# A change to a kernel

A Trainium2 kernel in raw Bass. Each change is traced through the code before it is run; then its result is given, and at the end why.

## The inputs

From the reference program:

~~~python
D_MODEL = 1024
BATCH = 1
SEQ = 512
DEPTH = 1
DEC_BATCH = 1
DEC_SEQ = 64
PAST_LEN = 512
CHUNK = 64
N_META = 16
RET_HEADS = 4
RET_DK = 64
RET_DV = 128
SWA_HEADS = 8
SWA_KV_HEADS = 2
SWA_HD = 64
WINDOW = 128
ROPE_THETA = 10000.0
N_GROUPS = 4
EXPERTS_PER_GROUP = 8
N_EXPERTS = N_GROUPS * EXPERTS_PER_GROUP
TOP_K_IN_GROUP = 2
EXPERT_FF = 256
EPS = 1e-6
NEG_INF = -1e30
RET_Q = RET_HEADS * RET_DK
RET_V = RET_HEADS * RET_DV
SWA_Q = SWA_HEADS * SWA_HD
SWA_KV = SWA_KV_HEADS * SWA_HD
MIX_WIDTH = RET_V + SWA_Q
IN_WIDTH = 2 * RET_Q + 2 * RET_V + SWA_Q + 2 * SWA_KV
SPLIT_POINTS = (RET_Q, 2 * RET_Q, 2 * RET_Q + RET_V, 2 * RET_Q + 2 * RET_V,
                2 * RET_Q + 2 * RET_V + SWA_Q, 2 * RET_Q + 2 * RET_V + SWA_Q + SWA_KV)
kernel_name = "hymba_retention_swa_hmoe_stream_step"
_drawn_inputs = setup_inputs
def setup_inputs(seed: int = 0) -> dict:
    key = jax.random.key(seed)
    ks = jax.random.split(key, 20)
    def nrm(k, shape, scale):
        return jax.random.normal(k, shape, jnp.float32) * scale
    return {
        "x_prompt": nrm(ks[0], (BATCH, SEQ, D_MODEL), 1.0),
        "x_sample": nrm(ks[1], (DEC_BATCH, DEC_SEQ, D_MODEL), 1.0),
        "cache_ret_state": nrm(ks[2], (DEPTH, DEC_BATCH, RET_HEADS, RET_DK, RET_DV), 0.1),
        "cache_swa_k": nrm(ks[3], (DEPTH, DEC_BATCH, WINDOW, SWA_KV_HEADS, SWA_HD), 1.0),
        "cache_swa_v": nrm(ks[4], (DEPTH, DEC_BATCH, WINDOW, SWA_KV_HEADS, SWA_HD), 1.0),
        "meta_tokens": nrm(ks[5], (N_META, D_MODEL), 1.0),
        "norm1_g": 1.0 + nrm(ks[6], (DEPTH, D_MODEL), 0.01),
        "w_in": nrm(ks[7], (DEPTH, D_MODEL, IN_WIDTH), D_MODEL ** -0.5),
        "q_norm_g": 1.0 + nrm(ks[8], (DEPTH, SWA_HD), 0.01),
        "k_norm_g": 1.0 + nrm(ks[9], (DEPTH, SWA_HD), 0.01),
        "ret_norm_g": 1.0 + nrm(ks[10], (DEPTH, RET_V), 0.01),
        "attn_sinks": nrm(ks[11], (DEPTH, SWA_HEADS), 0.5),
        "w_out": nrm(ks[12], (DEPTH, MIX_WIDTH, D_MODEL), MIX_WIDTH ** -0.5),
        "norm2_g": 1.0 + nrm(ks[13], (DEPTH, D_MODEL), 0.01),
        "w_group": nrm(ks[14], (DEPTH, D_MODEL, N_GROUPS), D_MODEL ** -0.5),
        "w_expert": nrm(ks[15], (DEPTH, D_MODEL, N_EXPERTS), D_MODEL ** -0.5),
        "w_gate": nrm(ks[16], (DEPTH, N_EXPERTS, D_MODEL, EXPERT_FF), D_MODEL ** -0.5),
        "w_up": nrm(ks[17], (DEPTH, N_EXPERTS, D_MODEL, EXPERT_FF), D_MODEL ** -0.5),
        "w_down": nrm(ks[18], (DEPTH, N_EXPERTS, EXPERT_FF, D_MODEL), EXPERT_FF ** -0.5),
    }
def setup_inputs(seed=0):
    import zlib
    import numpy as np
    out = dict(_drawn_inputs(seed))
    spreads = {}
    factors = {'norm1_g': 3.028,
     'q_norm_g': 8.0,
     'k_norm_g': 5.223,
     'ret_norm_g': 2.754,
     'attn_sinks': 8.0,
     'norm2_g': 3.124}
    for name, (base, spread) in spreads.items():
        noise = np.random.default_rng([zlib.crc32(name.encode()), seed]).standard_normal(out[name].shape)
        drawn = base * np.exp(spread * noise) if base else spread * noise
        out[name] = __import__('jax').numpy.asarray(drawn.astype(out[name].dtype))
    for name, factor in factors.items():
        out[name] = (out[name] * factor).astype(out[name].dtype)
    return out
~~~

## The kernel

This version passes the check below. Parts that the changes do not touch are left out, as marked.

~~~python
from contextlib import ExitStack
import numpy as np
import concourse.bass as bass
from concourse import mybir
ALU = mybir.AluOpType
ACT = mybir.ActivationFunctionType
F32 = mybir.dt.float32
F32R = mybir.dt.float32r
I32 = mybir.dt.int32
AX_X = mybir.AxisListType.X
P = 128
D = 1024
KD = D // P
SEQ, DEC, NMETA = 512, 64, 16
T_TOK = SEQ + DEC
T_ALL = T_TOK + NMETA
NT = 5
TAIL = 4
# ... lines 19 to 21 left out
QH, HD = 8, 64
# ... lines 23 to 26 left out
T_BOTH = T_TOK + DEC
NG, EPG = 4, 8
NE = NG * EPG
NPAIR = NE // 2
FF = 256
UNITS_A, UNITS_B = 10, 8
NUNIT = UNITS_A + UNITS_B
FIN_UNIT, OVER_UNIT, YTOK_UNIT, OH_UNIT = 12, 6, 6, 4
# ... lines 35 to 40 stand in the diff
EPS = 1e-6
NEG = -1e30
OFF = 65.0
FAR = 2047.0
C_RQK, C_RV, C_RG, C_SQ, C_SKV = 0, 512, 1024, 1536, 2048
CHUNKS = [(C_SKV, 256), (C_SQ, 512), (C_RQK, 512), (C_RV, 512), (C_RG, 512)]
SKV, SQ, RQK, RV, RG = range(5)
RING = 12
OUT_K = [4, 5, 6, 7, 0, 1, 2, 3]
ORDER = [TAIL, 0, 1, 2, 3]
# ... lines 51 to 72 left out
    at = {x: n for n, x in enumerate(lots)}
    before = [[] for _ in range(len(lots) + 8)]
    after = [[] for _ in range(len(lots) + 8)]
# ... lines 76 to 167 left out
def out_rows(t):
    return P if t < TAIL else DEC
def constants():
    p = np.arange(P)
    at, cols = {}, []
# ... lines 173 to 175 left out
        at[name] = (lo, lo + a.shape[1])
# ... lines 177 to 180 left out
    turn, engine = p % 4 + p % CAP // 32 * 4, p // 4 % 8
# ... lines 182 to 195 left out
    step = np.stack([p, np.where(p < DEC, p, p - DEC)], 0)[..., None] + 1.0
# ... lines 197 to 207 left out
def root_steps(eng, step, x, tmp, out=None):
# ... lines 209 to 221 left out
def stream_step(nc, consts, x_prompt, x_sample, cache_ret_state, cache_swa_k, cache_swa_v,
# ... lines 223 to 226 left out
    _, at = constants()
    NCONST = at["zeros"][0]
    hn_d = nc.dram_tensor("hn_d", [T_TOK, D], F32, kind="Internal").ap()
# ... lines 230 to 235 left out
    with ExitStack() as ctx:
        def sb(name, shape, dt=F32):
            return ctx.enter_context(nc.sbuf_tensor(name, shape, dt))
        def sem(name):
            return ctx.enter_context(nc.semaphore(name))
        cst = sb("cst", [P, NCONST])
        def const(name, rows=P):
            return cst[0:rows, at[name][0]:at[name][1]]
        ident, iota, slots = const("ident"), const("iota"), const("slots")
        cos_t = const("cos").rearrange("p (t d) -> p t d", t=NT)
# ... lines 246 to 251 stand in the diff
            pass
        sqT = sb("sqT", [P, DEEP, 4, P])
# ... lines 254 to 256 left out
        sb("x_rest", [P, NT * D - DEEP * (4 * P + 2 * KEYS + 4 * P) - 2 * NT * HD])
        g1T = sb("g1T", [P, KD])
        g2_both = sb("g2_both", [P, 2, KD])
# ... lines 260 to 271 left out
        ssq_qk = sb("ssq_qk", [P, NT * (QH + 2)])
# ... lines 273 to 282 left out
        def sba(name, shape, dt=F32):
            return attn.enter_context(nc.sbuf_tensor(name, shape, dt))
# ... lines 285 to 315 left out
        with nc.sbuf_tensor("w_raw", [P, RING, 512], F32) as w_raw:
# ... lines 317 to 329 left out
        with nc.sbuf_tensor("w_router", [P, KD, NG + NE], F32) as w_router:
            pass
        glu = sb("glu", [P, 2, FF])
        glu_flat = glu[:, :, :].rearrange("p a n -> p (a n)")
        with nc.sbuf_tensor("units_ahead_oh", [P, OH_UNIT, KD * FF], F32):
            with nc.sbuf_tensor("oh_last", [P, 2, NT, P], F32R) as oh_last:
                pass
        w_moe_a = sb("w_moe_a", [P, UNITS_A, KD * FF])
        with nc.sbuf_tensor("units_ahead", [P, FIN_UNIT - UNITS_A, KD * FF], F32):
            with nc.sbuf_tensor("y_last", [P, 2, 2, D], F32R) as y_last:
# ... lines 340 to 346 stand in the diff
        actv = sb("actv", [P, FF])
        actT = sb("actT", [P, 2, P])
        def gu_unit(p, e):
# ... lines 350 to 355 stand in the diff
        def dn_at(p, e):
            return w_moe_x[:, e, :] if p == 0 else units(6 * p + 2 + e, 1)[:, 0, :]
# ... lines 358 to 370 left out
        pair_dst = sb("pair_dst", [P, 2 * NT, 2 * NPAIR], F32R)
        wr_k = sb("wr_k", [P, 2, NT, 2])
        idx = sb("idx", [P, 2 * NPAIR], I32)
# ... lines 374 to 379 stand in the diff
        def y_tok(t, k):
            n = 2 * t + k
            return units(YTOK_UNIT + n // 2, 1)[:, 0, n % 2 * D:n % 2 * D + D]
        banks = ctx.enter_context(nc.psum_tensor("banks", [P, 8, 512], F32))
        acc2, sideA = banks[:, 0:2, :], banks[:, 2:8, :]
        acc, side = banks[:, 0:NT, :], banks[:, NT:8, :]
        side3 = side[:, 2, :]
        found = acc[:, NT - 1, :]
        c_in = sem("c_in")
        id_in = sem("id_in")
        x_in = [sem(f"x_in{t}") for t in range(NT)]
# ... lines 391 to 402 left out
        acc_done = sem("acc_done")
# ... lines 404 to 452 left out
        rows_clear = sem("rows_clear")
# ... lines 454 to 468 left out
        wr_ps = sem("wr_ps")
        wr_ev = sem("wr_ev")
        xg_in = [sem(f"xg_in{u}") for u in range(2)]
        xg_ps = sem("xg_ps")
# ... lines 473 to 479 left out
        y_ps = sem("y_ps")
        y_ev = sem("y_ev")
        y_out = [sem(f"y_out{u}") for u in range(2)]
# ... lines 483 to 486 left out
        L_xt = sem("L_xt")
# ... lines 488 to 493 left out
        L_y = sem("L_y")
        L_ye = sem("L_ye")
# ... lines 496 to 501 left out
        L_done = sem("L_done")
# ... lines 503 to 509 left out
        yl_hi = sem("yl_hi")
        yl_lo = sem("yl_lo")
        oh_fin = sem("oh_fin")
        fin_ps = sem("fin_ps")
        fin_out = sem("fin_out")
# ... lines 515 to 532 left out
        def _(sp):
            xp = x_prompt.rearrange("o (t p) d -> p (o t) d", p=P)
            def load_x(t):
                if t < TAIL:
                    sp.dma_start(x_sb[:, t, :], xp[:, t, :]).then_inc(x_in[t], 16)
                else:
                    sp.dma_start(x_sb[0:DEC, TAIL, :], x_sample.rearrange("o s d -> (o s) d")).then_inc(x_in[t], 16)
# ... lines 540 to 570 left out
            sp.dma_start(x_sb[DEC:DEC + NMETA, TAIL, :], meta_tokens).then_inc(x_in[TAIL], 16)
            sp.dma_start(g1T[:, :], norm1_g.rearrange("o (p k) -> p (o k)", k=KD)).then_inc(id_in, 16)
# ... lines 573 to 587 left out
            for i in range(2 * T_TOK // P):
                sp.dma_start(y_d[P * i:P * i + P, :], consts[:, NCONST:NCONST + D]).then_inc(y_zero, 16)
# ... lines 590 to 619 left out
            for p in range(4, LAST):
                sp.wait_ge(gu_ps, p - 2)
                load_gu(p)
                if p > 4:
                    sp.wait_ge(y_ps, p - 3)
                    load_dn(p - 1)
            sp.wait_ge(y_ps, LAST - 3)
            load_dn(LAST - 1)
            sp.wait_ge(gu_ps, LAST - 2)
            for half, landed in enumerate((first_half, gu_in[LAST % 4])):
                ks = slice(half * 4 * FF, half * 4 * FF + 4 * FF)
                for e in range(2):
                    for m, v in enumerate((gate_v, up_v)):
                        sp.dma_start(units(gu_unit(LAST, e) + m, 1)[:, 0, ks], v[2 * LAST + e][:, ks]
# ... lines 634 to 642 stand in the diff
                sp.wait_ge(y_ps, NPAIR)
                with sp.Fori(1, LEVELS) as lv:
                    with sp.Fori(0, NPAIR) as p:
                        it = (lv - 1) * NPAIR + p
                        sp.wait_ge(L_y, it + 1)
                        for e in range(2):
                            for m, v in enumerate((gate_v, up_v, down_v)):
                                sp.dma_start(units(OVER_UNIT + (2 * e + m if m < 2 else 4 + e), 1)[:, 0, :],
                                             v[bass.ds(p * 2 + e, 1)].rearrange("o p n -> p (o n)")
                                             ).then_inc(L_w, 16)
                sp.wait_ge(L_done, NPAIR * (LEVELS - 1) + 1)
            for u in range(2):
                sp.wait_ge(y_out[u], YOUT[u])
            for t in range(NT):
                n = out_rows(t)
                for k in range(2):
                    row0 = k * T_TOK + P * t
                    sp.dma_start(y_tok(t, k)[0:n, :], y_d[row0:row0 + n, :]).then_inc(yg_in[t], 16)
            yp = y_prompt.rearrange("o (t p) d -> p (o t) d", p=P)
            ys = y_sample.rearrange("o s d -> (o s) d")
# ... lines 663 to 671 stand in the diff
            def alone():
                pool.sem_inc(pool_pass, 1)
            pool.dma_start(g2_both[:, :, :], norm2_g).then_inc(g_in, 16)
# ... lines 675 to 679 left out
            def step(ins):
                ins.then_inc(root_step, 1)
                steps[0] += 1
                pool.wait_ge(root_step, steps[0])
# ... lines 684 to 691 left out
            def factors(c, t, b):
                cols = qk_cols(c, t) if t is not None else slice(NT * QH, NT * (QH + 2))
                n = cols.stop - cols.start
                pool.wait_ge(raw_sq_used, nth["sums", c, ORDER[-1] if t is None else t])
                step(nc.gpsimd.tensor_scalar(ms[:, 0:n], ssq_qk[:, cols], 1.0 / HD, EPS, ALU.mult, ALU.add))
                root_steps(nc.gpsimd, step, ms[:, 0:n], root[:, :, 0:n], rstd_qk[:, cols])
                pool.sem_inc(qk_root, 1)
            def ret_root(m, b):
                R = out_rows(RUNITS[m][0])
# ... lines 701 to 706 left out
            does = {"lo": low, "root": factors, "ro": ret_root}
            for kind, *args in STEPS:
# ... lines 709 to 715 stand in the diff
            def gather(p):
# ... lines 717 to 733 stand in the diff
                gather(p)
            pool.wait_ge(y_zero, 16 * (2 * T_TOK // P))
            for p in range(LAST - 1):
                if p + 4 < NPAIR:
                    gather(p + 4)
                scatter(p)
            pool.wait_ge(slots_ready, 1)
# ... lines 741 to 746 stand in the diff
                    with pool.Fori(0, NPAIR) as p:
                        it = (lv - 1) * NPAIR + p
                        pool.wait_ge(L_xt, it + 1)
                        alone()
                        nc.gpsimd.tensor_copy(idx_now[:, 0, :], idx[:, bass.ds(p, 1)]).then_inc(L_col, 1)
# ... lines 752 to 765 stand in the diff
        @block.tensor
        def _(pe):
# ... lines 768 to 772 left out
            def xT(t, half, b):
# ... lines 774 to 776 left out
                if half == 0:
                    pe.wait_ge(x_in[t], 16 if t < TAIL else 32)
                R = rows_of(t)
                xv = x_sb[0:R, t, :].rearrange("p (q k) -> p k q", k=KD)
# ... lines 781 to 785 left out
            def job(c, t, half, b):
# ... lines 787 to 805 left out
                for kk in range(4 * half, 4 * half + 4):
# ... lines 807 to 809 left out
                    cols = slice(256 * (kk % 2), 256 * (kk % 2) + 256) if c == SKV else slice(0, 512)
# ... lines 811 to 921 left out
            def meta_state(par, b):
                take(b)
                pe.wait_ge(acc_free, job_of(RV, TAIL) + 1)
                pe.wait_ge(posted, nth["post", RQK, TAIL])
# ... lines 926 to 1004 left out
            def find_rows(c, table, oh_rows, half=None):
                for j in range(2 * NT):
                    if half is not None and j % NT == 0:
                        pe.wait_ge(half, j // NT + 1)
                    l = mm(found[:, c:c + 2 * NPAIR], oh_rows[:, j, :], table[:, j, :], start=(j == 0),
                           stop=(j == 2 * NT - 1))
# ... lines 1011 to 1018 stand in the diff
            def gate_up(u, at_e, xu):
                for k in range(KD):
                    for e in range(2):
                        l = mm(acc[64 * e:64 * e + 64, u, :].rearrange("p (m f) -> p m f", m=2),
                               xgT[:, xu, k, 64 * e:64 * e + 64], units(at_e[e], 2)[:, :, k * FF:k * FF + FF],
                               start=(k == 0), stop=(k == KD - 1))
# ... lines 1025 to 1030 left out
            def down(mats):
                for n in range(2):
                    for j in range(2):
                        for e in range(2):
                            l = mm(acc[64 * e:64 * e + 64, 2 + n, :], actT[:, j, 64 * e:64 * e + 64],
                                   mats[e][:, j * D + n * 512:j * D + n * 512 + 512],
                                   start=(j == 0), stop=(j == 1))
                return l
            def rows_of_pair(p):
                u = p % 2
# ... lines 1041 to 1047 stand in the diff
                gate_up(p % 2, [gu_unit(p, e) for e in range(2)], p % 2).then_inc(gu_ps, 1)
            def act_T_of(p):
                pe.wait_ge(e_act, p + 1)
                act_T().then_inc(aT_ps, 1)
            def down_last(q):
# ... lines 1053 to 1063 stand in the diff
                            l = mm(acc[64 * e:64 * e + 64, 2 + n, :], actT[:, j, 64 * e:64 * e + 64],
                                   dn_at(p, e)[:, j * D + n * 512:j * D + n * 512 + 512],
                                   start=(j == 0), stop=(j == 1))
                    l.then_inc(y_ps, 1)
            def last_rows(i, q, first=False, final=False):
                R = out_rows(i)
                for n in range(2):
                    pe.wait_ge(yl_hi, 2 * q + n + 1)
                    pe.wait_ge(yl_lo, 2 * q + n + 1)
                    bank, cols = banks[0:R, FIN_BANKS[i] + n, :], slice(n * 512, n * 512 + 512)
                    mm(bank, oh_last[:, q, i, 0:R], y_last[:, q, 0, cols], start=first, stop=False)
                    l = mm(bank, oh_last[:, q, i, 0:R], y_last[:, q, 1, cols], start=False, stop=final)
                if final:
                    l.then_inc(fin_ps, 1)
            def down_of(p):
                pe.wait_ge(aT_ev, p + 1)
                pe.wait_ge(dn_in[p % 4], p // 4 * 32 + 32)
                if p:
                    pe.wait_ge(y_ev, p)
                down([dn_at(p, e) for e in range(2)]).then_inc(y_ps, 1)
            pe.wait_ge(idx_ready, 1)
            pe.wait_ge(wr_ready, 1)
# ... lines 1086 to 1092 stand in the diff
                for k in range(KD):
                    for e in range(2):
                        l = mm(acc[64 * e:64 * e + 64, 0, m * FF:m * FF + FF], xgT[:, 0, k, 64 * e:64 * e + 64],
                               units(gu_at(0, e, m), 1)[:, 0, k * FF:k * FF + FF], start=(k == 0), stop=(k == KD - 1))
# ... lines 1097 to 1101 left out
            for p in range(2, LAST):
# ... lines 1103 to 1105 left out
                down_of(p - 1)
            act_T_of(LAST - 1)
            down_last(0)
# ... lines 1109 to 1116 stand in the diff
                    pe.wait_ge(L_oh, lv)
                    find_rows(0, pair_dst, row_oh)
                    find_rows(32, pair_wr, row_oh.bitcast(F32)).then_inc(L_ips, 1)
# ... lines 1120 to 1126 stand in the diff
                        pe.wait_ge(L_act, it + 1)
                        act_T().then_inc(L_at, 1)
                        pe.wait_ge(L_ae, it + 1)
                        pe.wait_ge(L_ye, it + 1)
                        down([units(OVER_UNIT + 4 + e, 1)[:, 0, :] for e in range(2)]).then_inc(L_y, 1)
                pe.wait_ge(L_ye, NPAIR * (LEVELS - 1) + 1)
            def second_row(i):
                pe.wait_ge(yg_in[i], 32)
                for n in range(2):
                    mm(banks[:, FIN_BANKS[i] + n, :], ident, y_tok(i, 1)[:, n * 512:n * 512 + 512], start=False, stop=False)
            pe.wait_ge(xg_ev, NPAIR)
            for k in range(KD):
                if k == 0:
                    pe.wait_ge(first_half, first_half_in)
                if k == KD // 2:
                    pe.wait_ge(oh_fin, 1)
                    last_rows(0, 0, first=True)
                    pe.wait_ge(gu_in[LAST % 4], LAST // 4 * 64 + 64)
                for e in range(2):
                    l = mm(acc[64 * e:64 * e + 64, LAST % 2, :].rearrange("p (m f) -> p m f", m=2),
                           xgT[:, LAST % 2, k, 64 * e:64 * e + 64], units(gu_unit(LAST, e), 2)[:, :, k * FF:k * FF + FF],
                           start=(k == 0), stop=(k == KD - 1))
            l.then_inc(gu_ps, 1)
# ... lines 1150 to 1156 stand in the diff
                second_row(i)
                last_rows(i, 1, final=True)
            for i in (3, 4):
# ... lines 1160 to 1164 left out
        def _(act):
            af = nc.scalar.activation
            steps = [0]
            def step(ins):
                ins.then_inc(act_step, 1)
                steps[0] += 1
                act.wait_ge(act_step, steps[0])
# ... lines 1172 to 1179 left out
            def xT(t, half, b):
                R = rows_of(t)
                n = nth["xT", t, half]
                if half == 0:
                    act.wait_ge(x_in[t], 16 if t < TAIL else 32)
# ... lines 1185 to 1191 left out
                nc.scalar.copy(xT_hi[half][:, :, hi_cols(t)], part[:, half, :, 0:R]).then_inc(xt_hi, 1)
            def evict(c, t, b):
# ... lines 1194 to 1206 left out
                if both_parts(c, t):
                    act.wait_ge(posted, 1)
                    act.wait_ge(raw_sq_used, NT)
                    af(h_sq[0:DEC, :], acc2[DEC:2 * DEC, j % 2, :], ACT.Copy, scale=r1_up).then_inc(fold_lo, 1)
# ... lines 1211 to 1227 left out
            def gate_of(t, b):
# ... lines 1229 to 1231 left out
                if both_parts(RG, t):
                    act.wait_ge(raw_sq_used, 2 * NT)
                    af(tail_lo[0:DEC, :], acc2[DEC:2 * DEC, j % 2, :], ACT.Copy, scale=r1_up).then_inc(fold_lo, 1)
                    return
                af(gate[0:R, t, :], acc2[0:R, j % 2, :], ACT.Sigmoid, scale=rstd1[0:R, t:t + 1]).then_inc(gate_z, 1)
            def gate_sum(t, b):
                act.wait_ge(fold_sum, 1)
                af(tail_lo[0:DEC, :], gate[0:DEC, t, :], ACT.Sigmoid).then_inc(gate_z, 1)
            def high(e, b):
                s = e % RING
                act.wait_ge(raw_in[s], 16 * (e // RING + 1))
                nc.scalar.copy(w_hi[:, s, :], w_raw[:, s, :]).then_inc(hi_done, 1)
# ... lines 1244 to 1250 left out
            def keys_out(b):
                act.wait_ge(posted, NT)
                for out_p, out_s, rows_, old in ((k_prompt, k_sample, sk, ck), (v_prompt, v_sample, sv, cv)):
# ... lines 1254 to 1256 left out
                    act.dma_start(os[DEC:, :], rows_[0:DEC, TAIL, :]).then_inc(kv_out, 16)
                    act.dma_start(os[0:WINDOW - DEC, :], old[DEC:, :]).then_inc(kv_out, 16)
            def kT(t, b):
# ... lines 1260 to 1263 left out
                nc.scalar.copy(skT[:, P * t:P * t + R], sideA[:, b, 0:R]).then_inc(kT_ev, 1)
# ... lines 1265 to 1295 left out
            def value(i, b):
# ... lines 1297 to 1299 left out
                nc.scalar.copy(mix_hi[:, 2 * g + hh, P * t:P * t + R], sideA[:, b, 0:R]).then_inc(o_hi, 1)
# ... lines 1301 to 1308 left out
            def ret_T(m, b):
# ... lines 1310 to 1312 left out
                nc.scalar.copy(xT_hi_a[:, par:4:2, P * t:P * t + R], part_r[:, m % DEEP, :, 0:R]).then_inc(rm_hi, 1)
# ... lines 1314 to 1319 left out
            def square(n, t, b):
# ... lines 1321 to 1325 left out
                if n:
                    act.dma_start(hn_d[P * t:P * t + R, :], x_sb[0:R, t, :]).then_inc(hn_out, 16)
                af(xsq[0:R, :], x_sb[0:R, t, 512 * n:512 * n + 512], ACT.Square,
# ... lines 1329 to 1335 left out
                    does[kind](*args)
            act.wait_ge(r_exp, 1)
# ... lines 1338 to 1349 stand in the diff
                if p:
                    act.wait_ge(e_act, p)
                af(glu[:, 0, :], acc[:, p % 2, 0:FF], ACT.Sigmoid, scale=of).then_inc(e_exp, 1)
            act.wait_ge(wr_ev, 1)
# ... lines 1354 to 1364 stand in the diff
            with act.If(n_most > CAP):
                act.wait_ge(y_out[0], YOUT[0])
                act.wait_ge(y_out[1], YOUT[1])
                act.sem_inc(L_ye, 1)
                act.sem_inc(L_done, 1)
                with act.Fori(1, LEVELS) as lv:
                    with act.Fori(0, NPAIR) as p:
                        it = (lv - 1) * NPAIR + p
# ... lines 1373 to 1381 stand in the diff
        @block.vector
        def _(dve):
            tt = nc.vector.tensor_tensor
            ts = nc.vector.tensor_scalar
            stt = nc.vector.scalar_tensor_tensor
            red = nc.vector.tensor_reduce
            steps = [0]
            def step(ins):
                ins.then_inc(dve_step, 1)
                steps[0] += 1
                dve.wait_ge(dve_step, steps[0])
            step(nc.vector.memset(ssq[:, :], 1.0))
            dve.sem_inc(ssq_clear, 1)
            step(nc.vector.memset(ssq_qk[:, :], 1.0))
            step(nc.vector.memset(ssq2[:, :, :], 1.0))
            dve.sem_inc(ssq_clear, 1)
            def xT_low(n):
# ... lines 1399 to 1401 left out
                tt(xT_lo[half][:, :, P * t:P * t + R], part[:, half, :, 0:R],
                   xT_hi[half][:, :, hi_cols(t)].bitcast(F32), ALU.subtract).then_inc(xt_lo, 1)
# ... lines 1404 to 1439 left out
            def xT_end(b):
                xT_low(2 * NT)
                for half in range(2):
                    dve.wait_ge(xt_lo, 2 * NT)
                    nc.vector.tensor_copy(xT_hi[half][:, :, P * TAIL:P * TAIL + DEC],
                                          xT_lo[half][:, :, P * TAIL:P * TAIL + DEC].bitcast(F32)).then_inc(xt_lo, 1)
# ... lines 1446 to 1454 left out
            def sums(c, t, b):
                R, nh = (rows_of(t), 2) if c == SKV else (out_rows(t), QH)
                dve.wait_ge(raw_sq, nth["sums", c, t])
                red(ssq_qk[0:R, qk_cols(c, t)], h_sq[0:R, 0:nh * HD].rearrange("p (n d) -> p n d", n=nh), AX_X,
                    ALU.add).then_inc(raw_sq_used, 1)
# ... lines 1460 to 1501 left out
            def score(i, b):
# ... lines 1503 to 1516 left out
                tt(v[:, 6:8], sinks[0:R, h:h + 2], v[:, 2:4], ALU.add).then_inc(s_max, 1)
# ... lines 1518 to 1525 left out
            def value(i, b):
# ... lines 1527 to 1531 left out
                tt(lo, sideA[:, b, 0:R], mix_hi[:, 2 * g + hh, tok].bitcast(F32), ALU.subtract).then_inc(o_lo, 1)
# ... lines 1533 to 1547 left out
            def ret_out(m, b):
# ... lines 1549 to 1562 left out
                ts(ms_r[0:R, q, :], ssq[0:R, 0:2], 1.0 / RDV, EPS, ALU.mult, ALU.add).then_inc(ms_ready, 1)
            def gate_of(t, b):
                R = rows_of(t)
                j = job_of(RG, t)
                if both_parts(RG, t):
                    dve.wait_ge(fold_lo, 2)
                    stt(out=gate[0:DEC, t, :], in0=acc2[0:DEC, j % 2, :], scalar=rstd1[0:DEC, t:t + 1],
                        in1=tail_lo[0:DEC, :], op0=ALU.mult, op1=ALU.add).then_inc(fold_sum, 1)
# ... lines 1571 to 1574 left out
            def gate_sum(t, b):
                dve.wait_ge(gate_z, 1)
                tt(gate[0:DEC, t, :], gate[0:DEC, t, :], tail_lo[0:DEC, :], ALU.mult).then_inc(gate_ev, 1)
# ... lines 1578 to 1592 left out
            def ret_T(m, b):
# ... lines 1594 to 1604 left out
                tt(lo, part_r[:, q, :, 0:R], xT_hi_a[dst].bitcast(F32), ALU.subtract).then_inc(rm_lo, 1)
            def evict(c, t, b):
# ... lines 1607 to 1615 left out
                cols = slice(512 * (c - OUT0), 512 * (c - OUT0) + 512)
                dve.wait_ge(acc_done, j + 1)
                dve.wait_ge(x_in[t], 32 if t < TAIL else 48)
# ... lines 1619 to 1632 left out
            def logit(n, t, b):
# ... lines 1634 to 1640 left out
                else:
                    tt(logits[0:R, t, :], logits[0:R, t, :], ps, ALU.add).then_inc(lg_ev, 1)
# ... lines 1643 to 1702 left out
            step(tt(rank1[:, :, :], ps_rank, row1, ALU.add))
            step(stt(out=rank1.rearrange("p t e -> p (t e)"), in0=side3[:, 0:NE * NT], scalar=float(CAP),
                     in1=rank1.rearrange("p t e -> p (t e)"), op0=ALU.is_lt, op1=ALU.mult))
# ... lines 1706 to 1712 left out
            def rows_to_idx():
                return ts(idx[:, :], found[:, 0:2 * NPAIR], FAR, None, ALU.add)
            def to_wr():
                return nc.vector.tensor_copy(wr[:, :, :].rearrange("p c a -> p (c a)"), found[:, 32:32 + 2 * NPAIR])
# ... lines 1717 to 1722 stand in the diff
                if p >= 2:
                    dve.wait_ge(gu_ps, p - 1)
                tt(xgT[:, u], at[:, 0:2, :].rearrange("p b (j n) -> p (b j) n", j=4),
                   g2T.unsqueeze(2).to_broadcast([P, KD, P]), ALU.mult).then_inc(xg_ev, 1)
# ... lines 1727 to 1735 left out
            step(red(col(50), r4b[:, :, :], AX_X, ALU.add))
            step(ts(col(55), col(20), 1.0, None, ALU.add))
# ... lines 1738 to 1760 left out
            def act_in(p):
# ... lines 1762 to 1764 left out
                of = wr[:, :, p] if p < LAST else small[:, 157:159]
                glu_steps(p % 2, p, [of[:, c:c + 1] for c in range(2)]).then_inc(e_act, 1)
            def actT_in(p):
                dve.wait_ge(aT_ps, p + 1)
                if p:
                    dve.wait_ge(y_ps, p if p < LAST else NPAIR)
# ... lines 1771 to 1773 left out
            rows_in(1, acc[:, 2:4, :])
            dve.wait_ge(wr_ps, 1)
# ... lines 1776 to 1783 stand in the diff
                if p == LAST - 1:
                    step(nc.vector.tensor_copy(small[:, 152:154], idx[:, LAST - 1:NPAIR]))
                    for q in range(2):
                        for t in range(NT):
                            l = stt(out=oh_last[:, q, t, :], in0=iota, scalar=float(P * t - 1),
# ... lines 1789 to 1805 stand in the diff
                    dve.wait_ge(y_out[u], YOUT[u])
                with dve.Fori(1, LEVELS) as lv:
                    dve.wait_ge(L_done, (lv - 1) * NPAIR + 1)
# ... lines 1809 to 1813 left out
                    one(ts(level0[:, :], level0[:, :], float(CAP), None, ALU.add))
                    rows_of_level(one)
                    assert seen[0] == PER_LEVEL
                    dve.sem_inc(L_oh, 1)
# ... lines 1818 to 1829 stand in the diff
                        glu_steps(0, it, [wr_now[:, c, :] for c in range(2)], L_glu).then_inc(L_act, 1)
# ... lines 1831 to 1857 stand in the diff
_OUTS = [(1, SEQ, D), (1, DEC, D), (1, 1, RH, RDK, RDV), (1, 1, WINDOW, 2, HD), (1, 1, WINDOW, 2, HD),
         (1, 1, RH, RDK, RDV), (1, 1, WINDOW, 2, HD), (1, 1, WINDOW, 2, HD)]
def kernel(**inputs):
# ... lines 1861 to 1868 left out
    for name in _INS:
        a = _np.ascontiguousarray(inputs[name])
        if name == "norm2_g":
            a = _np.stack([a.reshape(P, KD), a.reshape(KD, P).T], 1)
# ... lines 1873 to 1884 left out
~~~

## The check

Each version is built for the chip and then run in the instruction-level simulator with its race detector on. The run must end, and the outputs must be finite and agree with the reference within bounds. A version can fail by a data race, a semaphore race, a deadlock, NaN or inf, wrong values, a read of memory that it has not written, or a refusal by the build. The simulator fills memory that was never written with NaN and refuses most reads of bytes that still belong to an earlier tile.

## Change 1, to the kernel above

~~~diff
--- before.py
+++ after.py
@@ -35,6 +35,7 @@
 LAST = NPAIR - 1
 YOUT = [16 * (NPAIR // 2 - 1)] * 2
 FIN_BANKS = [4, 0, 6, 2, 4]
+XROWS = 5
 CAP = 64
 LEVELS = T_TOK // CAP
 PER_LEVEL = 7
@@ -246,6 +247,9 @@
         sin_t = const("sin").rearrange("p (t d) -> p t d", t=NT)
         ret_scale = const("ret_scale").rearrange("p (a h) -> p a h", a=2)
         decay = const("decay").rearrange("p (a h) -> p a h", a=3)
+        with nc.sbuf_tensor("x_units", [P, 2, KD * FF], F32):
+            with nc.sbuf_tensor("x_row", [P, 1, D], F32) as x_row:
+                pass
         with nc.sbuf_tensor("x_sb", [P, NT, D], F32) as x_sb:
             pass
         with nc.sbuf_tensor("w_moe_x", [P, 2, KD * FF], F32) as w_moe_x:
@@ -340,7 +344,6 @@
                 pass
         w_moe_b = sb("w_moe_b", [P, UNITS_B, KD * FF])
         rows = sb("rows", [P, 2, D])
-        xg = rows
         with nc.sbuf_tensor("row_oh", [P, 2 * NT, P], F32R) as row_oh:
             pass
         y_sb = sb("y_sb", [P, 2, D])
@@ -350,6 +353,11 @@
             return max(6 * p - 2, 0) + 2 * e
         def gu_at(p, e, m):
             return 2 * m + e if p == 0 else gu_unit(p, e) + m
+        def xg(p):
+            b = p % XROWS
+            return rows[:, b, :] if b < 2 else x_row[:, 0, :] if b == 2 else y_sb[:, b - 3, :]
+        over_rows = rows[:, 1, :]
+        rides, rides_l = ssq_qk[:, 0:NPAIR], ssq_qk[:, NPAIR:2 * NPAIR]
         def units(i, n):
             i %= NUNIT
             return w_moe_a[:, i:i + n, :] if i < UNITS_A else w_moe_b[:, i - UNITS_A:i - UNITS_A + n, :]
@@ -374,6 +382,7 @@
         idx_now = sb("idx_now", [P, 2, 1], I32)
         wr = sb("wr", [P, 2, NPAIR])
         wr_now = sb("wr_now", [P, 2, 1])
+        ride_now = sb("ride_now", [P, 1])
         most = sb("most", [P, 1])
         most_i = sb("most_i", [P, 1], I32)
         w_k = sb("w_k", [P, 2, NT])
@@ -634,9 +643,6 @@
                                      ).then_inc(landed, 16)
             sp.wait_ge(y_ps, LAST - 2)
             load_dn(LAST)
-            for t in range(NT):
-                n = out_rows(t)
-                sp.dma_start(x_sb[0:n, t, :], hn_d[P * t:P * t + n, :]).then_inc(x_in[t], 16)
             sp.wait_ge(slots_ready, 1)
             n_most = sp.value_load(most_i[0:1, 0:1], min_val=0, max_val=T_TOK)
             with sp.If(n_most > CAP):
@@ -663,9 +669,9 @@
             for t in range(NT):
                 sp.wait_ge(y_fin, t + 1)
                 if t < TAIL:
-                    sp.dma_start(yp[:, t, :], x_sb[:, t, :]).then_inc(fin_out, 16)
+                    sp.dma_start(yp[:, t, :], y_tok(t, 0)).then_inc(fin_out, 16)
                 else:
-                    sp.dma_start(ys, x_sb[0:DEC, t, :]).then_inc(fin_out, 16)
+                    sp.dma_start(ys, y_tok(t, 0)[0:DEC, :]).then_inc(fin_out, 16)
             sp.wait_ge(fin_out, 16 * NT)
         @block.gpsimd
         def _(pool):
@@ -709,7 +715,9 @@
                 if kind in does:
                     does[kind](*args)
             pool.wait_ge(acc_done, NJ)
-            nc.gpsimd.memset(rows[:, :, :], 0.0).then_inc(rows_clear, 1)
+            for n, of in enumerate((y_sb[:, 1, 2 * NT * P - D:], x_row[DEC:, 0, :], rows[:, :, :])):
+                nc.gpsimd.memset(of, 0.0).then_inc(rows_clear, 1)
+                pool.wait_ge(rows_clear, n + 1)
             pool.wait_ge(ms2_rdy, 1)
             y2 = root_steps(nc.gpsimd, step, ms[:, 0:NT], root[:, :, 0:NT])
             nc.gpsimd.tensor_copy(rstd2[:, :], y2).then_inc(rstd2_rdy, 1)
@@ -717,17 +725,23 @@
                 u = p % 2
                 if p >= 2:
                     pool.wait_ge(xg_ps, p - 1)
-                pool.indirect_dma_start(out=xg[:, u, :], out_offset=None, in_=hn_d,
+                if p == 3:
+                    pool.wait_ge(wr_ps, 1)
+                if p >= XROWS:
+                    q = p - XROWS
+                    pool.wait_ge(y_out[q % 2], q // 2 * 16 + 16)
+                pool.indirect_dma_start(out=xg(p), out_offset=None, in_=hn_d,
                                         in_offset=bass.IndirectOffsetOnAxis(ap=idx[:, p:p + 1], axis=0),
                                         bounds_check=T_TOK - 1, oob_is_err=False).then_inc(xg_in[u], 16)
             def scatter(p):
                 u = p % 2
                 pool.wait_ge(y_ev, p + 1)
+                if p >= 2:
+                    pool.wait_ge(y_out[u], p // 2 * 16)
                 pool.indirect_dma_start(out=y_d, out_offset=bass.IndirectOffsetOnAxis(
                                             ap=idx[:, NPAIR + p:NPAIR + p + 1], axis=0),
-                                        in_=y_sb[:, u, :], in_offset=None,
+                                        in_=xg(p), in_offset=None,
                                         bounds_check=2 * T_TOK - 1, oob_is_err=False).then_inc(y_out[u], 16)
-            pool.wait_ge(rows_clear, 1)
             pool.wait_ge(hn_out, 16 * NT)
             pool.wait_ge(idx_ready, 1)
             for p in range(4):
@@ -741,6 +755,8 @@
             n_most = pool.value_load(most_i[0:1, 0:1], min_val=0, max_val=T_TOK)
             with pool.If(n_most > CAP):
                 pool.wait_ge(xg_ps, NPAIR)
+                for u in range(2):
+                    pool.wait_ge(y_out[u], YOUT[u])
                 with pool.Fori(1, LEVELS) as lv:
                     pool.wait_ge(L_idx, lv)
                     alone()
@@ -752,14 +768,14 @@
                         nc.gpsimd.tensor_copy(idx_now[:, 1, :], idx[:, bass.ds(p + NPAIR, 1)]).then_inc(L_col, 1)
                         pool.wait_ge(L_col, it * 2 + 2)
                         alone()
-                        pool.indirect_dma_start(out=xg[:, 0, :], out_offset=None, in_=hn_d,
+                        pool.indirect_dma_start(out=over_rows, out_offset=None, in_=hn_d,
                                                 in_offset=bass.IndirectOffsetOnAxis(ap=idx_now[:, 0, 0:1], axis=0),
                                                 bounds_check=T_TOK - 1, oob_is_err=False).then_inc(L_xg, 16)
                         pool.wait_ge(L_ye, it + 2)
                         alone()
                         pool.indirect_dma_start(out=y_d, out_offset=bass.IndirectOffsetOnAxis(
                                                     ap=idx_now[:, 1, 0:1], axis=0),
-                                                in_=y_sb[:, 0, :], in_offset=None,
+                                                in_=over_rows, in_offset=None,
                                                 bounds_check=2 * T_TOK - 1, oob_is_err=False).then_inc(L_out, 16)
                         pool.wait_ge(L_out, it * 16 + 16)
                         pool.sem_inc(L_done, 1)
@@ -1011,8 +1027,8 @@
                 return l
             pe.wait_ge(x2_add, 2 * NT)
             find_rows(0, pair_dst, row_oh, oh_ready).then_inc(idx_ps, 1)
-            def rows_T(u, into=side):
-                gv = xg[:, u, :].rearrange("p (q k) -> p k q", k=KD)
+            def rows_T(of, into=side):
+                gv = of.rearrange("p (q k) -> p k q", k=KD)
                 for k in range(KD):
                     l = nc.tensor.transpose(into[:, k // 4, (k % 4) * P:(k % 4) * P + P], gv[:, k, :], ident)
                 return l
@@ -1041,7 +1057,7 @@
                 if p:
                     pe.wait_ge(xg_ev, p)
                 pe.wait_ge(xg_in[u], p // 2 * 16 + 16)
-                rows_T(u).then_inc(xg_ps, 1)
+                rows_T(xg(p)).then_inc(xg_ps, 1)
             def gate_up_of(p):
                 pe.wait_ge(xg_ev, p + 1)
                 pe.wait_ge(gu_in[p % 4], p // 4 * 64 + 64)
@@ -1053,11 +1069,7 @@
                 p = LAST - 1 + q
                 pe.wait_ge(aT_ev, p + 1)
                 pe.wait_ge(dn_in[p % 4], p // 4 * 32 + 32)
-                if q:
-                    pe.wait_ge(yl_hi, 2)
-                    pe.wait_ge(yl_lo, 2)
-                else:
-                    pe.wait_ge(y_ev, p)
+                pe.wait_ge(y_ev, p + q)
                 for n in range(2):
                     for j in range(2):
                         for e in range(2):
@@ -1086,7 +1098,7 @@
             find_rows(32, pair_wr, row_oh.bitcast(F32)).then_inc(wr_ps, 1)
             rows_of_pair(0)
             pe.wait_ge(xg_in[1], 16)
-            rows_T(1, acc[:, 2:4, :]).then_inc(xg_ps, 1)
+            rows_T(xg(1), acc[:, 2:4, :]).then_inc(xg_ps, 1)
             pe.wait_ge(xg_ev, 1)
             pe.wait_ge(gu_in[0], 64)
             for m in range(2):
@@ -1109,8 +1121,7 @@
             pe.wait_ge(slots_ready, 1)
             n_most = pe.value_load(most_i[0:1, 0:1], min_val=0, max_val=T_TOK)
             with pe.If(n_most > CAP):
-                pe.wait_ge(yl_hi, 2)
-                pe.wait_ge(yl_lo, 2)
+                pe.wait_ge(y_ev, NPAIR)
                 pe.sem_inc(L_xt, 1)
                 pe.sem_inc(L_y, 1)
                 with pe.Fori(1, LEVELS) as lv:
@@ -1120,7 +1131,7 @@
                     with pe.Fori(0, NPAIR) as p:
                         it = (lv - 1) * NPAIR + p
                         pe.wait_ge(L_xg, it * 16 + 16)
-                        rows_T(0).then_inc(L_xt, 1)
+                        rows_T(over_rows).then_inc(L_xt, 1)
                         pe.wait_ge(L_xe, it + 1)
                         pe.wait_ge(L_w, it * 96 + 96)
                         gate_up(0, (OVER_UNIT, OVER_UNIT + 2), 0).then_inc(L_gu, 1)
@@ -1150,7 +1161,6 @@
             act_T_of(LAST)
             last_rows(1, 0, first=True)
             down_last(1)
-            second_row(0)
             last_rows(2, 0, first=True)
             last_rows(0, 1, final=True)
             for i in (1, 2):
@@ -1338,12 +1348,6 @@
             step(af(r4b[:, :, :], r4[:, :, :], ACT.Exp))
             af(small[:, 20:25], small[:, 25:30], ACT.Exp).then_inc(r_expd, 1)
             af(small[:, 155:156], ident[:, 0:1], ACT.Sigmoid)
-            def pair_out(p):
-                u = p % 2
-                act.wait_ge(y_ps, p + 1)
-                if p >= 2:
-                    act.wait_ge(y_out[u], p // 2 * 16)
-                nc.scalar.copy(y_sb[:, u, :], acc[:, 2:4, :].rearrange("p b n -> p (b n)")).then_inc(y_ev, 1)
             def pair_exp(p):
                 of = wr[:, 0, p:p + 1] if p < LAST else small[:, 157:158]
                 act.wait_ge(gu_ps, p + 1)
@@ -1354,11 +1358,11 @@
             pair_exp(0)
             for p in range(1, LAST):
                 pair_exp(p)
-                pair_out(p - 1)
             def highs(q):
                 for n in range(2):
-                    act.wait_ge(y_ps, LAST + 2 * q + n)
-                    nc.scalar.copy(y_last[:, q, 0, n * 512:n * 512 + 512], acc[:, 2 + n, :]).then_inc(yl_hi, 1)
+                    act.wait_ge(y_ev, LAST + 2 * q + n)
+                    cols = slice(n * 512, n * 512 + 512)
+                    nc.scalar.copy(y_last[:, q, 0, cols], xg(LAST - 1 + q)[:, cols]).then_inc(yl_hi, 1)
             highs(0)
             act.wait_ge(slots_ready, 1)
             n_most = act.value_load(most_i[0:1, 0:1], min_val=0, max_val=T_TOK)
@@ -1373,9 +1377,6 @@
                         act.wait_ge(L_gu, it + 1)
                         act.wait_ge(L_wrn, it + 1)
                         af(glu[:, 0, :], acc[:, 0, 0:FF], ACT.Sigmoid, scale=wr_now[:, 0, :]).then_inc(L_ex, 1)
-                        act.wait_ge(L_y, it + 2)
-                        act.wait_ge(L_done, it + 1)
-                        nc.scalar.copy(y_sb[:, 0, :], acc[:, 2:4, :].rearrange("p b n -> p (b n)")).then_inc(L_ye, 1)
                 act.wait_ge(L_act, NPAIR * (LEVELS - 1))
             pair_exp(LAST)
             highs(1)
@@ -1717,6 +1718,9 @@
             dve.wait_ge(idx_ps, 1)
             step(rows_to_idx())
             dve.sem_inc(idx_ready, 1)
+            def firsts(out):
+                return ts(out, found[:, NPAIR:2 * NPAIR], T_TOK - FAR, None, ALU.is_lt)
+            step(firsts(rides))
             def rows_in(p, at=side):
                 u = p % 2
                 dve.wait_ge(xg_ps, p + 1)
@@ -1776,8 +1780,14 @@
             step(to_wr())
             step(nc.vector.tensor_copy(small[:, 157:159], wr[:, :, LAST:NPAIR].rearrange("p c o -> p (c o)")))
             dve.sem_inc(wr_ev, 1)
+            def ride(p, flag, of):
+                return stt(out=of, in0=of, scalar=flag, in1=acc[:, 2:4, :].rearrange("p b n -> p (b n)"),
+                           op0=ALU.mult, op1=ALU.add)
             for p in range(LAST):
                 act_in(p)
+                if p:
+                    dve.wait_ge(y_ps, p)
+                    ride(p - 1, rides[:, p - 1:p], xg(p - 1)).then_inc(y_ev, 1)
                 if p + 2 < NPAIR:
                     rows_in(p + 2)
                 actT_in(p)
@@ -1789,17 +1799,22 @@
                                     in1=small[:, 152 + q:153 + q].to_broadcast([P, P]), op0=ALU.add, op1=ALU.is_equal)
                     l.then_inc(oh_fin, 1)
             def lows(q):
+                of = xg(LAST - 1 + q)
+                for n in range(2):
+                    cols = slice(n * 512, n * 512 + 512)
+                    dve.wait_ge(y_ps, LAST + 2 * q + n)
+                    stt(out=of[:, cols], in0=of[:, cols], scalar=rides[:, LAST - 1 + q:LAST + q], in1=acc[:, 2 + n, :],
+                        op0=ALU.mult, op1=ALU.add).then_inc(y_ev, 1)
                 for n in range(2):
                     cols = slice(n * 512, n * 512 + 512)
                     dve.wait_ge(yl_hi, 2 * q + n + 1)
-                    tt(y_last[:, q, 1, cols], acc[:, 2 + n, :], y_last[:, q, 0, cols].bitcast(F32), ALU.subtract
+                    tt(y_last[:, q, 1, cols], of[:, cols], y_last[:, q, 0, cols].bitcast(F32), ALU.subtract
                        ).then_inc(yl_lo, 1)
             lows(0)
-            def row_in(t, k):
+            def row_in(t):
                 R = out_rows(t)
                 dve.wait_ge(yg_in[t], 32)
-                dve.wait_ge(x_in[t], 48 if t < TAIL else 64)
-                step(tt(x_sb[0:R, t, :], x_sb[0:R, t, :], y_tok(t, k)[0:R, :], ALU.add))
+                step(tt(y_tok(t, 0)[0:R, :], y_tok(t, 0)[0:R, :], y_tok(t, 1)[0:R, :], ALU.add))
             n_most = dve.value_load(most_i[0:1, 0:1], min_val=0, max_val=T_TOK)
             with dve.If(n_most > CAP):
                 for u in range(2):
@@ -1818,12 +1833,14 @@
                     dve.wait_ge(L_ips, lv)
                     dve.wait_ge(L_xt, (lv - 1) * NPAIR + 1)
                     to_wr()
+                    firsts(rides_l)
                     rows_to_idx().then_inc(L_idx, 1)
                     with dve.Fori(0, NPAIR) as p:
                         it = (lv - 1) * NPAIR + p
                         dve.wait_ge(L_xt, it + 2)
                         tt(xgT[:, 0], side[:, 0:2, :].rearrange("p b (j n) -> p (b j) n", j=4),
                            g2T.unsqueeze(2).to_broadcast([P, KD, P]), ALU.mult).then_inc(L_xe, 1)
+                        nc.vector.tensor_copy(ride_now[:, :], rides_l[:, bass.ds(p, 1)])
                         nc.vector.tensor_copy(wr_now[:, :, :], wr[:, :, bass.ds(p, 1)]).then_inc(L_wrn, 1)
                         dve.wait_ge(L_wrn, it + 1)
                         dve.wait_ge(L_ex, it + 1)
@@ -1831,27 +1848,23 @@
                         dve.wait_ge(L_at, it + 1)
                         nc.vector.tensor_copy(actT[:, :, :], side3[:, 0:2 * P].rearrange("p (j n) -> p j n", j=2)
                                               ).then_inc(L_ae, 1)
+                        dve.wait_ge(L_y, it + 2)
+                        ride(0, ride_now[:, 0:1], over_rows).then_inc(L_ye, 1)
                 dve.wait_ge(L_y, NPAIR * (LEVELS - 1) + 1)
             act_in(LAST)
             actT_in(LAST)
             def sums_in(i):
                 R, b = out_rows(i), FIN_BANKS[i]
                 dve.wait_ge(fin_ps, i + 1)
-                tt(x_sb[0:R, i, :], x_sb[0:R, i, :], banks[0:R, b:b + 2, :].rearrange("p b n -> p (b n)"), ALU.add
+                tt(y_tok(i, 0)[0:R, :], y_tok(i, 0)[0:R, :], banks[0:R, b:b + 2, :].rearrange("p b n -> p (b n)"), ALU.add
                    ).then_inc(y_fin, 1)
-            for t in range(2):
-                row_in(t, 0)
+            row_in(0)
             lows(1)
             sums_in(0)
-            row_in(2, 0)
-            sums_in(1)
-            row_in(3, 0)
-            row_in(3, 1)
-            sums_in(2)
-            row_in(4, 0)
-            row_in(4, 1)
-            sums_in(3)
-            sums_in(4)
+            for i in range(1, NT):
+                if i > 2:
+                    row_in(i)
+                sums_in(i)
 _INS = ["x_prompt", "x_sample", "cache_ret_state", "cache_swa_k", "cache_swa_v", "meta_tokens", "norm1_g",
         "w_in", "q_norm_g", "k_norm_g", "ret_norm_g", "attn_sinks", "w_out", "norm2_g", "w_group",
         "w_gate", "w_up", "w_down"]
~~~

### Trace

1. The diff, in order.
- `XROWS = 5`.
- New `x_row` [P,1,D], allocated behind a throw-away `x_units` of 16384 B.
- `xg = rows` removed. `xg(p)` rotates over `rows` 0 and 1, `x_row`, `y_sb` 0 and 1. `over_rows`, `rides`, `rides_l` (in `ssq_qk`) and `ride_now` are new.
- SP: reload of `x_sb` removed; final stores read `y_tok(t, 0)`.
- Pool: three memsets on `rows_clear`; new waits in `gather` (`wr_ps`, `y_out`) and `scatter` (`y_out`); overflow branch uses `over_rows`.
- PE: `rows_T` takes an operand; `down_last` and the branch wait on `y_ev`; `second_row(0)` removed.
- ACT: `pair_out` removed; `highs` waits on `y_ev` and reads `xg`.
- DVE: `firsts` reads `found` (bank 4); `ride` and `lows` read banks 2 and 3 and increment `y_ev`; final sums go into `y_tok`.

2. Addresses. `x_sb` is 5 × 4096 B and is allocated at the point that `x_units` has just released. `x_row` starts 16384 B further on, so it covers `x_sb[:, TAIL, :]`. `w_moe_x` covers bytes 0 to 16383 and stays clear of it. `row_oh` is 10 × 128 = 1280 words and `y_sb`, 2048 words, starts at the same place. `2 * NT * P - D` = 256, so the first memset covers words 1280 to 2047 of `y_sb`. Permanent growth is `ride_now` alone.

3. Counts of `y_ev`, with LAST = 15. The DVE loop runs p = 0..14 and rides pairs 0..13, giving 14. `lows(0)` brings 15 and 16, `lows(1)` 17 and 18. `highs(q)` waits `LAST + 2 * q + n` = 15, 16, 17, 18, each the `stt` of its own half. `down_last(0)` waits 14 and `down_last(1)` waits 16, so banks 2 and 3 are drained before each overwrite. `y_ps` reaches 14 from `down_of` 0..13, then 15 to 18, matching the waits in `lows`. All counts agree.

4. Pool order: gather 0..3, then gather(4), scatter(0), gather(5), scatter(1) and so on. gather(5) has q = 0 and waits `y_out[0]` ≥ 16, with scatter(0) already issued. gather(10) has q = 5 and waits `y_out[1]` ≥ 48, which is scatters 1, 3, 5; it is issued at p = 6, after scatter(5). gather(15) has q = 10 and waits `y_out[0]` ≥ 96. In each case scatter q is the newest DMA on that semaphore, and `pool.wait_ge(y_out[u], p // 2 * 16)` keeps one in flight. Scatters 0..13 give 7 × 16 = 112 = YOUT. Could a wait be met early? No, only the full count of scatter q meets it.

5. Cycle check. DVE trip p waits `y_ps` ≥ p, which is `down_of(p - 1)`. That needs `aT_ev` ≥ p from DVE trip p − 1 and `y_ev` ≥ p − 1 from the ride of the same earlier trip. The rest of the PE loop, lines 1103 to 1105, is left out. The printed waits point backwards only.

6. Buffer reuse. A gather into slot b follows the scatter of pair p − 5, which followed the ride through `pool.wait_ge(y_ev, p + 1)`. The ride follows the gather and the transposes through `xg_in`, `xg_ev`, `gu_ps` and `y_ps`. gather(3) overwrites `row_oh` bytes after `pool.wait_ge(wr_ps, 1)`, carried by the last `find_rows` matmul. gather(2) overwrites the tail of `x_sb` after `hn_out` ≥ 80, `ms2_rdy` and `idx_ready`. `xg(14)` is `y_sb[:, 1, :]`, `xg(15)` is `rows[:, 0, :]`, and `over_rows` last served pair 11, covered by the YOUT waits. These orderings hold.

7. Neighbours of `step(firsts(rides))`. It stands after `dve.sem_inc(idx_ready, 1)` and reads `found[:, 16:32]` in bank 4. PE passes `idx_ready`, then writes bank 4 with `find_rows(32, ...)`. The Trainium skill, PSUM page, states that disjoint columns of one bank and quadrant still collide. PE also waits `wr_ready`; the line that increments it is left out. This point stays open and carries no verdict. The operands are legal: `ride` and the `stt` in `lows` take one PSUM tensor and an SBUF pointer scalar.

8. Values. `firsts` is 1 where `found + FAR < T_TOK`, that is for the first choice, so the residual row is added once per token. Tile 0 sums `y_tok(0,0)` and `y_tok(0,1)` on DVE, with `second_row(0)` removed to match. Tiles 1 and 2 take the second row on PE, whose `pe.wait_ge(yg_in[i], 32)` reaches `sums_in` through `fin_ps`. Tiles 3 and 4 use `row_in`. The arithmetic is consistent.

9. Who writes `x_row` before its first read? The first read is `rows_T(xg(2))`, which transposes all 128 partitions. There are two writers under that name. The memset covers `x_row[DEC:, 0, :]`, partitions 64 to 127. The gather has `bounds_check=T_TOK - 1, oob_is_err=False`, and `idx` is `found + FAR`. An empty slot has no one-hot match, so its index is 2047, above 575, and no source row exists for it. The passing version cleared all of `rows` before such gathers, which fits rows that are skipped.

10. Are there empty slots in partitions 0 to 63 of pair 2? `gate_up` gives columns `64 * e:64 * e + 64` to expert e, with CAP = 64. There are 576 × 2 = 1152 choices over 32 experts, 36 on average. The first expert of pair 2 would need 64 tokens or more to fill its partitions. With these inputs some twenty or thirty slots are expected to stay empty. Those bytes were last written as `x_sb[0:DEC, TAIL, :]`, never as `x_row`. The check refuses a read of bytes that still belong to an earlier tile, so this read falls under it.

11. The same question for `y_sb`. `xg(3)` is words 0 to 1023 and no memset touches them. `xg(4)` is words 1024 to 2047, of which 1024 to 1279 are not cleared. `pair_out`, which wrote `y_sb` in full before every read, is gone. Empty slots of pairs 3 and 4 therefore hold `row_oh` bytes when `rows_T` reads them. Both experts of both pairs would have to be full to avoid this. The leftover numbers are finite, so the fault is one of ownership, not NaN.

12. Weighing. Counts, reuse and arithmetic close in steps 3 to 6 and 8. The bank 4 access in step 7 is only possible and turns on an omitted line. The reads in steps 9 to 11 occur on every schedule. One reservation remains: the Trainium skill does not say whether a gather that skips rows is booked as writing its whole destination; if so, the version could pass. The forecast is that the run stops at `rows_T(xg(2))`, or at `rows_T(xg(3))` at the latest, on bytes that still belong to `x_sb` or `row_oh`.

Verdict before the run: it reads memory that it has not written, or goes out of bounds (chance of passing: 36 in 100).

### Result

The version passed the check. It also gave the right result on a Trainium2 chip.

## Why change 1 passed

A near version failed with a data race:

~~~text
RaceCondition: Serialization hazard (Pool instruction with Q7 core 4 writing SBUF partitions 64-79 then Pool instruction with Q7 core 0 writing SBUF partitions 64-79): the earlier instruction is Pool instruction #246 and engine Pool is only synchronized with Pool instructions through #245 when the current instruction issues; two Q7 cores both reading, or both writing, the same 16 SBUF partitions at the same time can corrupt data and hang the Pool engine (seen on trn2 hardware). Make the Pool engine wait for the earlier instruction's completion before it issues the current one.
Earlier instruction:
[cut]
~~~

From that version to this one:

~~~diff
--- before.py
+++ after.py
@@ -716,7 +716,7 @@
                     does[kind](*args)
             pool.wait_ge(acc_done, NJ)
-            nc.gpsimd.memset(y_sb[:, 1, 2 * NT * P - D:], 0.0)
-            nc.gpsimd.memset(x_row[DEC:, 0, :], 0.0)
-            nc.gpsimd.memset(rows[:, :, :], 0.0).then_inc(rows_clear, 1)
+            for n, of in enumerate((y_sb[:, 1, 2 * NT * P - D:], x_row[DEC:, 0, :], rows[:, :, :])):
+                nc.gpsimd.memset(of, 0.0).then_inc(rows_clear, 1)
+                pool.wait_ge(rows_clear, n + 1)
             pool.wait_ge(ms2_rdy, 1)
             y2 = root_steps(nc.gpsimd, step, ms[:, 0:NT], root[:, :, 0:NT])
@@ -743,5 +743,4 @@
                                         in_=xg(p), in_offset=None,
                                         bounds_check=2 * T_TOK - 1, oob_is_err=False).then_inc(y_out[u], 16)
-            pool.wait_ge(rows_clear, 1)
             pool.wait_ge(hn_out, 16 * NT)
             pool.wait_ge(idx_ready, 1)
~~~

The tightest place is the three Pool memsets. The message states the rule: two Q7 cores must not write the same 16 partitions at once. The Trainium skill, "GPSIMD Engine Reference", adds that consecutive Pool instructions are no barrier between cores.

Cores count from the operand's start partition. The `y_sb` memset starts at 0, so core 4 writes partitions 64-79. `x_row[DEC:, 0, :]` starts at 64, so core 0 writes them. Of the three memsets only these two, in this order, give core 4 and then core 0 on partitions 64-79, as in the message. The message is cut before it prints #246; the `y_sb` memset fits it. The near version issued them back to back; here `pool.wait_ge(rows_clear, n + 1)` follows each one. The kernel before the change had only one memset at this spot. The near version on a chip: not run.

The empty slots hold: the memsets clear words 1280 to 2047 of `y_sb`, past `row_oh`, and partitions 64 to 127 of `x_row`, of which the `meta_tokens` load had reached 64 to 79. The rest likely holds finite `x_sb` and `row_oh` data. An empty slot gets flag 0 in `ride`, is skipped by the scatter's bounds check, and should match no column of `oh_last`, so it only has to be finite. This version also gave the right result on the chip.

The trace in hindsight. Step 10 went wrong: "The check refuses a read of bytes that still belong to an earlier tile, so this read falls under it." It assumed that the rows which the gather skips still belong to the released `x_sb`. Step 11 repeated this for `y_sb`, and step 12 built on both its false forecast of a stop at `rows_T(xg(2))` or `rows_T(xg(3))`. The passing version makes those reads and none was refused; the run does not show whether aliases go untracked or the gather counts as a full write, the reservation of step 12.

The code pointed the other way: `2 * NT * P - D:` begins exactly where `row_oh` ends, and `DEC:` where the `x_sample` load ends (the `meta_tokens` load above it stops at partition 79), so the clearing spares what `row_oh` and the `x_sample` load write at those addresses and does not clear all of `y_sb` and `x_row` by name.

No step examined the memsets as neighbours on Pool, where the different start partitions and `pool.wait_ge(rows_clear, n + 1)` decide the case. The counts in steps 3 and 4 recount correctly. The bank 4 question of step 7 produced no report.

To carry over. When a raw Bass change reuses aliased SBUF as the target of a gather that skips rows, check that every byte read has some earlier finite writer at that address, not only under that name. When it adds consecutive Pool instructions with different start partitions, check for a completion wait between them.
